# Tail of the kernel: gain multiply, residual add and output stores of the last token tile

A Trainium2 kernel in raw Bass, reviewed for correctness before it was run.

## The reference

~~~python
import math
import jax, jax.numpy as jnp
from jax import lax
import numpy as np
D_MODEL = 1024
BATCH = 1
SEQ = 256
DEPTH = 2
N_EVEN = (DEPTH + 1) // 2
N_ODD = DEPTH // 2
D_A = D_MODEL // 2
A_CONV = 3
D_B = D_MODEL // 2
POOL_WINDOWS = (2, 4, 8, 16)
POOL_GROUPS = len(POOL_WINDOWS)
POOL_GC = D_B // POOL_GROUPS
EV_IN = 3 * D_A + D_B
EV_MIX = D_A + D_B
D_C = D_MODEL // 2
HEAD_DIM = 64
H_C = D_C // HEAD_DIM
Q_BLOCK = 128
D_D = D_MODEL // 2
D_CONV = 31
OD_IN = 3 * D_C + H_C + 2 * D_D
OD_MIX = D_C + D_D
D_FF = int(math.ceil((8 * D_MODEL / 3) / 256) * 256)
ALPHA = (2.0 * DEPTH) ** 0.25
BETA = (8.0 * DEPTH) ** -0.25
LN_EPS = 1e-5
def layer_norm(x, g, b):
    x32 = x.astype(jnp.float32)
    mu = jnp.mean(x32, axis=-1, keepdims=True)
    var = jnp.mean(jnp.square(x32 - mu), axis=-1, keepdims=True)
    y = (x32 - mu) * lax.rsqrt(var + LN_EPS)
    return (y * g.astype(jnp.float32) + b.astype(jnp.float32)).astype(x.dtype)
def causal_dwconv(x, w):
    k = w.shape[0]
    return lax.conv_general_dilated(
        x, w[:, None, :].astype(x.dtype), window_strides=(1,), padding=[(k - 1, 0)],
        dimension_numbers=("NWC", "WIO", "NWC"), feature_group_count=x.shape[-1])
def short_gated_conv(p_a, conv_w):
    b_gate = p_a[..., :D_A]
    c_gate = p_a[..., D_A:2 * D_A]
    val = p_a[..., 2 * D_A:]
    return b_gate * causal_dwconv(c_gate * val, conv_w)
def multiscale_pool(u, w_grp, scale):
    bsz, s, _ = u.shape
    u32 = u.astype(jnp.float32).reshape(bsz, s, POOL_GROUPS, POOL_GC)
    cs = jnp.cumsum(u32, axis=1)
    pos = jnp.arange(s)
    pooled = []
    for g, win in enumerate(POOL_WINDOWS):
        c = cs[:, :, g]
        lagged = jnp.pad(c, ((0, 0), (win, 0), (0, 0)))[:, :s]
        cnt = jnp.minimum(pos + 1, win).astype(jnp.float32)[None, :, None]
        pooled.append((c - lagged) / cnt)
    pooled = (jnp.stack(pooled, axis=2) - u32).astype(u.dtype)
    y = jnp.einsum("bsgc,gcd->bsgd", pooled, w_grp).reshape(bsz, s, D_B)
    return y * scale
def forgetting_attention(q, k, v, log_f):
    s_len = q.shape[1]
    cum = jnp.cumsum(log_f.astype(jnp.float32), axis=1).transpose(0, 2, 1)
    scale = 1.0 / math.sqrt(HEAD_DIM)
    outs = []
    for blk in range(s_len // Q_BLOCK):
        q0, q1 = blk * Q_BLOCK, (blk + 1) * Q_BLOCK
        logits = jnp.einsum("bqhd,bkhd->bhqk", q[:, q0:q1], k[:, :q1]).astype(jnp.float32) * scale
        logits = logits + cum[:, :, q0:q1, None] - cum[:, :, None, :q1]
        mask = jnp.arange(q0, q1)[:, None] >= jnp.arange(q1)[None, :]
        logits = jnp.where(mask[None, None], logits, -1e30)
        probs = jax.nn.softmax(logits, axis=-1).astype(v.dtype)
        outs.append(jnp.einsum("bhqk,bkhd->bqhd", probs, v[:, :q1]))
    return jnp.concatenate(outs, axis=1)
def conformer_conv(p_d, dw_w, dw_b, cn_g, cn_b):
    h = p_d[..., :D_D] * jax.nn.sigmoid(p_d[..., D_D:])
    h = causal_dwconv(h, dw_w) + dw_b
    h = layer_norm(h, cn_g, cn_b)
    return jax.nn.silu(h)
def even_mixer(x, w_in, conv_w, pool_w, pool_scale, w_out):
    p = x @ w_in
    y_a = short_gated_conv(p[..., :3 * D_A], conv_w)
    y_b = multiscale_pool(p[..., 3 * D_A:], pool_w, pool_scale)
    return jnp.concatenate([y_a, y_b], axis=-1) @ w_out
def odd_mixer(x, w_in, forget_b, dw_w, dw_b, cn_g, cn_b, w_out):
    bsz, s, _ = x.shape
    p = x @ w_in
    q = p[..., :D_C].reshape(bsz, s, H_C, HEAD_DIM)
    k = p[..., D_C:2 * D_C].reshape(bsz, s, H_C, HEAD_DIM)
    v = p[..., 2 * D_C:3 * D_C].reshape(bsz, s, H_C, HEAD_DIM)
    log_f = jax.nn.log_sigmoid((p[..., 3 * D_C:3 * D_C + H_C] + forget_b).astype(jnp.float32))
    y_c = forgetting_attention(q, k, v, log_f).reshape(bsz, s, D_C)
    y_d = conformer_conv(p[..., 3 * D_C + H_C:], dw_w, dw_b, cn_g, cn_b)
    return jnp.concatenate([y_c, y_d], axis=-1) @ w_out
def swiglu(x, w_in, w_out):
    h = x @ w_in
    return (jax.nn.silu(h[..., :D_FF]) * h[..., D_FF:]) @ w_out
def first_inputs(seed: int = 0) -> dict:
    key = jax.random.key(seed)
    ks = jax.random.split(key, 24)
    f32 = jnp.float32
    nrm = lambda k, shape, s: jax.random.normal(k, shape, f32) * s
    x = jax.random.normal(ks[0], (BATCH, SEQ, D_MODEL), f32)
    ev_w_in = nrm(ks[1], (N_EVEN, D_MODEL, EV_IN), D_MODEL ** -0.5)
    ev_conv_w = nrm(ks[2], (N_EVEN, A_CONV, D_A), A_CONV ** -0.5)
    ev_pool_w = nrm(ks[3], (N_EVEN, POOL_GROUPS, POOL_GC, POOL_GC), POOL_GC ** -0.5)
    ev_pool_scale = 1.0 + nrm(ks[4], (N_EVEN, D_B), 0.1)
    ev_w_out = nrm(ks[5], (N_EVEN, EV_MIX, D_MODEL), EV_MIX ** -0.5 * BETA)
    col_scale = jnp.ones((OD_IN,), f32).at[2 * D_C:3 * D_C].set(BETA)
    od_w_in = nrm(ks[6], (N_ODD, D_MODEL, OD_IN), D_MODEL ** -0.5) * col_scale
    od_forget_b = jax.random.uniform(ks[7], (N_ODD, H_C), f32, 1.0, 4.0)
    od_dw_w = nrm(ks[8], (N_ODD, D_CONV, D_D), D_CONV ** -0.5)
    od_dw_b = nrm(ks[9], (N_ODD, D_D), 0.02)
    od_cn_g = 1.0 + nrm(ks[10], (N_ODD, D_D), 0.05)
    od_cn_b = nrm(ks[11], (N_ODD, D_D), 0.02)
    od_w_out = nrm(ks[12], (N_ODD, OD_MIX, D_MODEL), OD_MIX ** -0.5 * BETA)
    ln_mix_g = 1.0 + nrm(ks[13], (DEPTH, D_MODEL), 0.05)
    ln_mix_b = nrm(ks[14], (DEPTH, D_MODEL), 0.02)
    ln_ffn_g = 1.0 + nrm(ks[15], (DEPTH, D_MODEL), 0.05)
    ln_ffn_b = nrm(ks[16], (DEPTH, D_MODEL), 0.02)
    ffn_w_in = nrm(ks[17], (DEPTH, D_MODEL, 2 * D_FF), D_MODEL ** -0.5)
    ffn_w_out = nrm(ks[18], (DEPTH, D_FF, D_MODEL), D_FF ** -0.5 * BETA)
    return {"x": x, "ev_w_in": ev_w_in, "ev_conv_w": ev_conv_w, "ev_pool_w": ev_pool_w,
            "ev_pool_scale": ev_pool_scale, "ev_w_out": ev_w_out, "od_w_in": od_w_in,
            "od_forget_b": od_forget_b, "od_dw_w": od_dw_w, "od_dw_b": od_dw_b,
            "od_cn_g": od_cn_g, "od_cn_b": od_cn_b, "od_w_out": od_w_out,
            "ln_mix_g": ln_mix_g, "ln_mix_b": ln_mix_b, "ln_ffn_g": ln_ffn_g,
            "ln_ffn_b": ln_ffn_b, "ffn_w_in": ffn_w_in, "ffn_w_out": ffn_w_out}
def first_block(x, ev_w_in, ev_conv_w, ev_pool_w, ev_pool_scale, ev_w_out, od_w_in,
              od_forget_b, od_dw_w, od_dw_b, od_cn_g, od_cn_b, od_w_out,
              ln_mix_g, ln_mix_b, ln_ffn_g, ln_ffn_b, ffn_w_in, ffn_w_out):
    for layer in range(DEPTH):
        i = layer // 2
        if layer % 2 == 0:
            mix = even_mixer(x, ev_w_in[i], ev_conv_w[i], ev_pool_w[i], ev_pool_scale[i], ev_w_out[i])
        else:
            mix = odd_mixer(x, od_w_in[i], od_forget_b[i], od_dw_w[i], od_dw_b[i],
                            od_cn_g[i], od_cn_b[i], od_w_out[i])
        x = layer_norm(ALPHA * x + mix, ln_mix_g[layer], ln_mix_b[layer])
        x = layer_norm(ALPHA * x + swiglu(x, ffn_w_in[layer], ffn_w_out[layer]),
                       ln_ffn_g[layer], ln_ffn_b[layer])
    return x
ATTN_HEADS = 8
ATTN_WIDTH = ATTN_HEADS * HEAD_DIM
GLA_HEADS = 4
GLA_DK = 64
GLA_DV = 128
GLA_K_WIDTH = GLA_HEADS * GLA_DK
GLA_V_WIDTH = GLA_HEADS * GLA_DV
GLA_GATE_RANK = 16
GLA_TAU = 16.0
GLA_CHUNK = 64
MIX_WIDTH = ATTN_WIDTH + GLA_V_WIDTH
IN_WIDTH = 3 * ATTN_WIDTH + 2 * GLA_K_WIDTH + 2 * GLA_V_WIDTH + GLA_GATE_RANK
D_FF_2 = -(-8 * D_MODEL // (3 * 256)) * 256
ROPE_THETA = 500000.0
ROPE_DIM = HEAD_DIM // 4
DILATED_PATTERNS = ((128, 1), (512, 4), (2048, 16))
N_PATTERNS = len(DILATED_PATTERNS)
N_KEYS = DILATED_PATTERNS[0][0] // DILATED_PATTERNS[0][1] + 1
RMS_EPS = 1e-6
F32 = jnp.float32
def rmsnorm(x, g):
    xf = x.astype(F32)
    y = xf * lax.rsqrt(jnp.mean(xf * xf, axis=-1, keepdims=True) + RMS_EPS)
    return (y * g.astype(F32)).astype(x.dtype)
def rope_partial(x, pos):
    half = ROPE_DIM // 2
    inv = ROPE_THETA ** (-(jnp.arange(half, dtype=F32) * 2.0) / ROPE_DIM)
    ang = pos.astype(F32)[:, None] * inv[None, :]
    cos = jnp.cos(ang)[None, :, None, :]
    sin = jnp.sin(ang)[None, :, None, :]
    xr = x[..., :ROPE_DIM].astype(F32)
    x1, x2 = xr[..., :half], xr[..., half:]
    rot = jnp.concatenate([x1 * cos - x2 * sin, x2 * cos + x1 * sin], axis=-1).astype(x.dtype)
    return jnp.concatenate([rot, x[..., ROPE_DIM:]], axis=-1)
def dilated_attention(q, k, v):
    B, S, H, hd = q.shape
    nblk = S // Q_BLOCK
    dists = jnp.concatenate([d * jnp.arange(w // d + 1) for (w, d) in DILATED_PATTERNS])
    q_blocks = q.reshape(B, nblk, Q_BLOCK, H, hd).transpose(1, 0, 2, 3, 4)
    starts = jnp.arange(nblk) * Q_BLOCK
    scale = hd ** -0.5
    def block(args):
        q_blk, start = args
        pos = start + jnp.arange(Q_BLOCK)
        idx = pos[:, None] - dists[None, :]
        valid = idx >= 0
        idx_c = jnp.maximum(idx, 0)
        kg = jnp.take(k, idx_c, axis=1).astype(F32)
        vg = jnp.take(v, idx_c, axis=1).astype(F32)
        s = jnp.einsum('bqhd,bqnhd->bhqn', q_blk.astype(F32), kg) * scale
        s = jnp.where(valid[None, None], s, -jnp.inf)
        s = s.reshape(B, H, Q_BLOCK, N_PATTERNS, N_KEYS)
        lse = jax.nn.logsumexp(s, axis=-1, keepdims=True)
        p = jnp.exp(s - lse)
        o_pat = jnp.einsum('bhqpn,bqpnhd->bhqpd', p,
                           vg.reshape(B, Q_BLOCK, N_PATTERNS, N_KEYS, H, hd))
        w = jax.nn.softmax(lse, axis=-2)
        o = jnp.sum(w * o_pat, axis=-2)
        return o.transpose(0, 2, 1, 3).astype(q.dtype)
    out = lax.map(block, (q_blocks, starts))
    return out.transpose(1, 0, 2, 3, 4).reshape(B, S, H, hd)
def gla_chunked(q, k, v, g):
    B, S, H, dk = q.shape
    dv = v.shape[-1]
    C = GLA_CHUNK
    nc = S // C
    def chunks(t):
        return t.astype(F32).reshape(B, nc, C, H, t.shape[-1]).transpose(1, 0, 3, 2, 4)
    causal = jnp.tril(jnp.ones((C, C), dtype=bool))
    def step(state, inp):
        qc, kc, vc, gc = inp
        b = jnp.cumsum(gc, axis=-2)
        o_inter = jnp.einsum('bhtk,bhkv->bhtv', qc * jnp.exp(b), state)
        diff = b[:, :, :, None, :] - b[:, :, None, :, :]
        decay = jnp.exp(jnp.where(causal[None, None, :, :, None], diff, -jnp.inf))
        attn = jnp.einsum('bhtk,bhsk,bhtsk->bhts', qc, kc, decay)
        o_intra = jnp.einsum('bhts,bhsv->bhtv', attn, vc)
        b_last = b[:, :, -1:, :]
        state = jnp.exp(b_last[:, :, 0, :])[..., None] * state + \
            jnp.einsum('bhsk,bhsv->bhkv', kc * jnp.exp(b_last - b), vc)
        return state, o_intra + o_inter
    s0 = jnp.zeros((B, H, dk, dv), F32)
    _, o = lax.scan(step, s0, (chunks(q) * (dk ** -0.5), chunks(k), chunks(v), chunks(g)))
    return o.transpose(1, 0, 3, 2, 4).reshape(B, S, H, dv).astype(v.dtype)
def hybrid_mixer(h, w_in, gla_w_gate_up, gla_b_gate, gla_out_norm, attn_out_norm, w_out):
    B, S, _ = h.shape
    proj = h @ w_in
    cuts = [ATTN_WIDTH, 2 * ATTN_WIDTH, 3 * ATTN_WIDTH,
            3 * ATTN_WIDTH + GLA_K_WIDTH, 3 * ATTN_WIDTH + 2 * GLA_K_WIDTH,
            3 * ATTN_WIDTH + 2 * GLA_K_WIDTH + GLA_V_WIDTH,
            3 * ATTN_WIDTH + 2 * GLA_K_WIDTH + 2 * GLA_V_WIDTH]
    aq, ak, av, gq, gk, gv, gr, g_low = jnp.split(proj, cuts, axis=-1)
    pos = jnp.arange(S)
    aq = rope_partial(aq.reshape(B, S, ATTN_HEADS, HEAD_DIM), pos)
    ak = rope_partial(ak.reshape(B, S, ATTN_HEADS, HEAD_DIM), pos)
    av = av.reshape(B, S, ATTN_HEADS, HEAD_DIM)
    a_out = dilated_attention(aq, ak, av).reshape(B, S, ATTN_WIDTH)
    a_out = rmsnorm(a_out, attn_out_norm)
    z = g_low @ gla_w_gate_up + gla_b_gate
    log_alpha = jax.nn.log_sigmoid(z.astype(F32)) / GLA_TAU
    o = gla_chunked(gq.reshape(B, S, GLA_HEADS, GLA_DK),
                    gk.reshape(B, S, GLA_HEADS, GLA_DK),
                    gv.reshape(B, S, GLA_HEADS, GLA_DV),
                    log_alpha.reshape(B, S, GLA_HEADS, GLA_DK))
    o = rmsnorm(o, gla_out_norm.reshape(GLA_HEADS, GLA_DV)).reshape(B, S, GLA_V_WIDTH)
    g_out = o * jax.nn.silu(gr)
    mixed = jnp.concatenate([a_out, g_out], axis=-1)
    return mixed @ w_out
def swiglu_2(h, w_gate, w_up, w_down):
    return (jax.nn.silu(h @ w_gate) * (h @ w_up)) @ w_down
def second_inputs(seed: int = 0) -> dict:
    key = jax.random.key(seed)
    ks = jax.random.split(key, 16)
    L, D = DEPTH, D_MODEL
    def nrm(k, shape, fan_in):
        return jax.random.normal(k, shape, F32) * (fan_in ** -0.5)
    def gain(k, shape):
        return 1.0 + 0.05 * jax.random.normal(k, shape, F32)
    return {
        "x": jax.random.normal(ks[0], (BATCH, SEQ, D), F32),
        "mix_pre_norm": gain(ks[1], (L, D)),
        "mix_post_norm": gain(ks[2], (L, D)),
        "ffn_pre_norm": gain(ks[3], (L, D)),
        "ffn_post_norm": gain(ks[4], (L, D)),
        "w_in": nrm(ks[5], (L, D, IN_WIDTH), D),
        "gla_w_gate_up": nrm(ks[6], (L, GLA_GATE_RANK, GLA_K_WIDTH), GLA_GATE_RANK),
        "gla_b_gate": 0.1 * jax.random.normal(ks[7], (L, GLA_K_WIDTH), F32),
        "gla_out_norm": gain(ks[8], (L, GLA_V_WIDTH)),
        "attn_out_norm": gain(ks[9], (L, ATTN_WIDTH)),
        "w_out": nrm(ks[10], (L, MIX_WIDTH, D), MIX_WIDTH),
        "w_gate": nrm(ks[11], (L, D, D_FF_2), D),
        "w_up": nrm(ks[12], (L, D, D_FF_2), D),
        "w_down": nrm(ks[13], (L, D_FF_2, D), D_FF_2),
    }
def second_block(x, mix_pre_norm, mix_post_norm, ffn_pre_norm, ffn_post_norm, w_in,
              gla_w_gate_up, gla_b_gate, gla_out_norm, attn_out_norm, w_out,
              w_gate, w_up, w_down):
    h = x
    for l in range(DEPTH):
        m = hybrid_mixer(rmsnorm(h, mix_pre_norm[l]), w_in[l], gla_w_gate_up[l], gla_b_gate[l],
                         gla_out_norm[l], attn_out_norm[l], w_out[l])
        h = h + rmsnorm(m, mix_post_norm[l])
        f = swiglu_2(rmsnorm(h, ffn_pre_norm[l]), w_gate[l], w_up[l], w_down[l])
        h = h + rmsnorm(f, ffn_post_norm[l])
    return h
def setup_inputs(seed=0):
    out = dict(first_inputs(seed))
    for name, value in second_inputs(seed + 1).items():
        if name != "x":
            out[name + "_2"] = value
    return out
def reference(
    x, ev_w_in, ev_conv_w, ev_pool_w, ev_pool_scale, ev_w_out, od_w_in, od_forget_b, od_dw_w,
    od_dw_b, od_cn_g, od_cn_b, od_w_out, ln_mix_g, ln_mix_b, ln_ffn_g, ln_ffn_b, ffn_w_in,
    ffn_w_out, mix_pre_norm_2, mix_post_norm_2, ffn_pre_norm_2, ffn_post_norm_2, w_in_2,
    gla_w_gate_up_2, gla_b_gate_2, gla_out_norm_2, attn_out_norm_2, w_out_2, w_gate_2, w_up_2,
    w_down_2,
):
    x = first_block(
        x, ev_w_in, ev_conv_w, ev_pool_w, ev_pool_scale, ev_w_out, od_w_in, od_forget_b,
        od_dw_w, od_dw_b, od_cn_g, od_cn_b, od_w_out, ln_mix_g, ln_mix_b, ln_ffn_g, ln_ffn_b,
        ffn_w_in, ffn_w_out,
    )
    return second_block(
        x, mix_pre_norm_2, mix_post_norm_2, ffn_pre_norm_2, ffn_post_norm_2, w_in_2,
        gla_w_gate_up_2, gla_b_gate_2, gla_out_norm_2, attn_out_norm_2, w_out_2, w_gate_2,
        w_up_2, w_down_2,
    )
_drawn_inputs = setup_inputs
def setup_inputs(seed=0):
    import zlib
    import numpy as np
    out = dict(_drawn_inputs(seed))
    spreads = {}
    factors = {'od_cn_b': 3.993}
    for name, (base, spread) in spreads.items():
        noise = np.random.default_rng([zlib.crc32(name.encode()), seed]).standard_normal(out[name].shape)
        drawn = base * np.exp(spread * noise) if base else spread * noise
        out[name] = __import__('jax').numpy.asarray(drawn.astype(out[name].dtype))
    for name, factor in factors.items():
        out[name] = (out[name] * factor).astype(out[name].dtype)
    return out
~~~

## The kernel before

This version passed the check below.

Parts that the change does not touch are left out, as marked.

~~~python
from contextlib import ExitStack
import concourse.bass as bass
from concourse import mybir
ALU = mybir.AluOpType
ACT = mybir.ActivationFunctionType
AX_X = mybir.AxisListType.X
F32 = mybir.dt.float32
F32R = mybir.dt.float32r
I32 = mybir.dt.int32
P = 128
D = 1024
SEQ = 256
NT = SEQ // P
KD = D // P
CH = 512
D_FF = 2816
FC = 256
NC = D_FF // FC
KF = D_FF // P
HALF = D // 2
DEPTH = 2
ALPHA = (2.0 * DEPTH) ** 0.25
LN_EPS = 1e-5
RMS_EPS = 1e-6
HEADS = 8
HD = 64
SCALE = HD ** -0.5
MASKED = -1e30
TAPS = 31
QUADS = 8
ROPE_HALF = 8
ROPE_THETA = 500000.0
RANK = 16
GLA_H = 4
GLA_DK = 64
GLA_DV = 128
GLA_SCALE = GLA_DK ** -0.5
GLA_TAU = 16.0
DILATED = ((128, 1), (512, 4), (2048, 16))
WINDOWS = (2, 4, 8, 16)
PAD = 16
LAYERS = ("even", "odd", "hyb", "hyb")
EV_COLS = (512, 1024, 1536, 0)
OD_COLS = (1544, 2056, 0, 512, 1024)
HY_COLS = (1536, 0, 512, 2048, 2560, 1024)
COLS = (EV_COLS, OD_COLS, HY_COLS, HY_COLS)
OD_F = 1536
HY_LOW = 3072
GATES = 8
TINY = {1: (0, GATES), 2: (GATES, RANK), 3: (GATES + RANK, RANK)}
TINY_W = GATES + 2 * RANK
LEVELS = (128, 64, 32, 16, 8, 4, 2, 1)
C_IDENT = 0
C_ONE = C_IDENT + P
C_CAUSAL = C_ONE + 1
C_DIL = C_CAUSAL + P
C_COS = C_DIL + 3 * P
C_SIN = C_COS + NT * ROPE_HALF
C_LEVEL = C_SIN + NT * ROPE_HALF
C_POOL = C_LEVEL + (len(LEVELS) - 1) * P
C_EYE = C_POOL + len(WINDOWS) * PAD
N_CONST = C_EYE + 32
R_EVCONV, R_PSCALE, R_DW, R_DWB, R_CNG, R_CNB, R_GLAB = 0, 3, 4, 35, 36, 37, 38
N_ROWS = 39
PROW = 16 * 7
PARAMS = 16 * 9
N_W = 12
HALVED = 3
LOOP = 3
MOVE_AFTER = {3: NC - 4, 7: NC - 3, 11: NC - 2, 13: NC - 1}
def shape_constants():
# ... lines 72 to 96 left out
    c[:, C_EYE:C_EYE + 32] = np.tile(np.eye(32), (4, 1))
# ... lines 98 to 124 left out
def blocks_kernel(nc, a, out):
    ctx = ExitStack()
    with ctx:
# ... lines 128 to 144 left out
        rows, at_rows = place("rows", [P, 3, D], F32)
        nbuf, _ = place("nbuf", [P, D], F32)
        const, _ = place("const", [P, N_CONST], F32)
        pcol, _ = place("pcol", [P, 4, N_ROWS], F32)
# ... lines 149 to 163 left out
        Y_LO = KF - KD
# ... lines 165 to 174 left out
        N_PROBS = 4
# ... lines 176 to 178 left out
        cum_rows = nc.dram_tensor("cum_rows", (GATES, SEQ), F32, kind="Internal").ap()
# ... lines 180 to 189 left out
        PADT = TAPS - 1
        o_d1 = scratch("o_d1", [P, NT, CH], 3)
        o_d2 = scratch("o_d2", [P, NT, CH], 4)
        XW = SEQ + 4 * (QUADS - 1)
# ... lines 194 to 202 left out
        FIRST_QUADS, PAIR_QUADS = 4, 3
# ... lines 204 to 219 left out
        mv = stat[:, 24:28].rearrange("p (t s) -> p t s", t=NT)
        rstd = stat[:, 28:30]
        ssq = stat[:, 122:126].rearrange("p (t h) -> p t h", t=NT)
        ssq2 = stat[:, 32:34]
# ... lines 224 to 235 left out
        ps = ctx.enter_context(nc.psum_tensor("ps", [P, 8, CH], F32))
        acc, tb = ps[:, 0:4, :], ps[:, 4:8, :]
        IN_BANK = ((0, 2), (1, 3))
        EV_LAST = (6, 7)
        BY_CHANNEL = {0: (1, 2, 3)}
        FFN_BANK = ((0, 2), (6, 7), (1, 3))
        FFN_BUF = (0, 1, 0)
        NA = [len(c) for c in COLS]
# ... lines 244 to 250 left out
        U_END = u
# ... lines 252 to 256 left out
                return t + 1
            return 2 * (1 + sum(NA[1:l])) + (2 * t + c if c < 2 else 2 * c + t) + 1
        def in_bank(l, c):
            return EV_LAST if (l, c) == (0, 3) else IN_BANK[c % 2]
        def glu_at(l, c, t):
            if isinstance(c, int) and c < 2:
                return 2 * NC * l + 2 * t + c + 1
            return c * 2 + (2 * NC * l + t + 1)
        NB = 2 * len(LAYERS)
        is_ln = [LAYERS[k // 2] != "hyb" for k in range(NB)]
        pre = [k + 1 < NB and LAYERS[(k + 1) // 2] == "hyb" for k in range(NB)]
        def sem(name):
            return ctx.enter_context(nc.semaphore(name))
        every = list(range(len(LAYERS)))
        attn = [1, 2, 3]
        hyb = [2, 3]
        def stage(name, per, layers=None):
            return Stage(sem(name), per, every if layers is None else layers)
        raw_in = [sem(f"raw_in{i}") for i in range(N_W)]
        x_in = [[sem(f"x_in{t}_{h}") for h in range(2)] for t in range(NT)]
        const_in, prow_in, params_in, rows_in, out_done = sem("const_in"), sem("prow_in"), sem("params_in"), sem("rows_in"), sem("out_done")
        w_high, w_low, w_used = sem("w_high"), sem("w_low"), sem("w_used")
        left_in = [sem(f"left_in{u}") for u in range(HALVED)]
        left_high, left_low, grp_in, blank_set = sem("left_high"), sem("left_low"), sem("grp_in"), sem("blank_set")
        acc_done, last_half = sem("acc_done"), sem("last_half")
        a_out = sem("a_out")
        silu_done, glu_done = sem("silu_done"), sem("glu_done")
        h_turned, h_high, h_low = stage("h_turned", NC), stage("h_high", NC), stage("h_low", NC)
        bounds = list(range(NB))
        x_turned, x_high, x_low = (stage(n, 4, bounds) for n in ("x_turned", "x_high", "x_low"))
        acc_read = stage("acc_read", NT, bounds)
        spread = stage("spread", NT, [k for k in bounds if is_ln[k]])
        half_squared, half_gained, squared = (
            stage(n, NT, [k for k in bounds if not is_ln[k]]) for n in ("half_squared", "half_gained", "squared"))
        scaled = stage("scaled", NT, bounds)
        spread2 = stage("spread2", NT, [k for k in bounds if pre[k]])
        scaled2 = stage("scaled2", NT, [k for k in bounds if pre[k]])
        x_sum = stage("x_sum", NT, [k for k in bounds if pre[k]])
        x_ready = stage("x_ready", 2 * NT, bounds)
        act_step, dve_step, pool_step = sem("act_step"), sem("dve_step"), sem("pool_step")
        set_up, tiny_high, params_turned, params_out = sem("set_up"), sem("tiny_high"), sem("params_turned"), sem("params_out")
        tiny_done = sem("tiny_done")
        e_turned, e_act, e_dve = stage("e_turned", 4, [0]), stage("e_act", 4, [0]), stage("e_dve", 4, [0])
        e_pooled, e_high, e_low = stage("e_pooled", 1, [0]), stage("e_high", 6, [0]), stage("e_low", 6, [0])
        o_gated, o_turned, o_padded = stage("o_gated", 3, [1]), stage("o_turned", 3, [1]), stage("o_padded", 1, [1])
        o_fsum, o_fbiased, o_fcum = (stage(n, 1, [1]) for n in ("o_fsum", "o_fbiased", "o_fcum"))
        o_soft = stage("o_soft", 1, [1])
        cum_kept, cum_spread = sem("cum_kept"), sem("cum_spread")
        o_built, o_edged, o_quad = stage("o_built", 2, [1]), stage("o_edged", 2, [1]), stage("o_quad", 8, [1])
# ... lines 306 to 321 left out
        NL = len(LEVELS)
# ... lines 323 to 348 left out
            if not ffn:
                r += [(2, 0, a["attn_out_norm_2"][j]), (2, HALF, a["gla_out_norm_2"][j])]
            return r
        def rows_at(k):
            return 16 * sum(len(norm_rows(i)) for i in range(k + 1))
        def pre_row(k):
            return rows[:, 2 if is_ln[k] else 1, :]
        def heads(ap, n):
            return ap.rearrange("p (h d) -> p h d", h=n)
        def level_view(ap, m):
            return ap.rearrange("p b (j s m) -> p (b j) s m", s=2, m=m)
        def by_block(bank):
            return ps[:, bank, :].rearrange("p (b n) -> p b n", b=2)
        def blocks(bank):
            return by_block(4 + bank)
        def moved_at(l, c):
            r = c % LOOP
            return 64 * (len(range(r, NC, LOOP)) * l + c // LOOP + 1)
        def tile_done(eng, t, l, phase, c=0):
            if t == 0:
                eng.wait_ge(acc_done, acc_at(l, phase, c))
            else:
                last = {"A": U_A[l] + 3, "B": U_B[l] + KD - 1, "C": U_C[l] + 3, "D": U_D[l] + KF - 1}[phase]
                eng.wait_ge(w_used, c * 4 + (last + 1) if phase in "AC" else last + 1)
        def out_order(l):
            return range(KD) if LAYERS[l] == "odd" else (4, 5, 6, 7, 0, 1, 2, 3)
        def y_part(l, i):
            t = i % 2
            if LAYERS[l] == "hyb":
                return (4, t, 1 + 2 * t) if i < 2 else (0, t, 4 + t)
            return (0 if i < 2 else 4), t, 4 + t
        LEVEL_STEP = ((2, 1), (2, 3), (3, 0), (3, 2), (3, 3), (4, 1), (4, 2), (5, 0), (5, 2))
        LEVELS_AFTER = {1: (0, 1), 2: (2, 3, 4), 3: (5, 6), 4: (7,)}
        def p_out(l, h):
            return p_even if h % 2 == 0 else p_odd_a if LAYERS[l] == "odd" else p_odd_v
        def right(ap, m):
            return ap.rearrange("p (j s m) -> p j s m", s=2, m=m)[:, :, 1, :]
        def turn_after(k):
            return 5 if k % 2 and is_ln[k] and not pre[k] else 7
        def level_rows(h):
            return slice(GLA_DK * (h % 2), GLA_DK * (h % 2 + 1)), h // 2
        def kept_at(h, t):
            return 4 * (h % 2) + 2 * (h // 2) + t
        def far_at(h):
            return 2 * (h % 2) + h // 2
        prow_rows = (
            (R_EVCONV, a["ev_conv_w"][0]), (R_PSCALE, a["ev_pool_scale"]), (R_DW, a["od_dw_w"][0]), (R_DWB, a["od_dw_b"]),
            (R_CNG, a["od_cn_g"]), (R_CNB, a["od_cn_b"]), (R_GLAB, a["gla_b_gate_2"].rearrange("(o l) n -> o (l n)", o=1)))
        block = ctx.enter_context(nc.Block())
        @block.sync
        def _(sp):
            def load(v, left, right, split, whole=True, between=None):
                if not v.fresh:
                    sp.wait_ge(w_used, v.n - N_W + 1)
                dst = raw[:, v.slot, :].rearrange("p (i h n) -> p i h n", i=2, h=2) if split else raw[:, v.slot, :]
                sp.dma_start(dst[:, :, 0, :] if split else dst[:, 0:CH], left).then_inc(raw_in[v.slot] if whole else left_in[v.slot], 16)
                if between:
                    between()
                sp.dma_start(dst[:, :, 1, :] if split else dst[:, CH:2 * CH], right).then_inc(raw_in[v.slot], 16)
            def ffn_chunk(l, c, j, unit0):
                gate, up = w_ffn(l)
# ... lines 410 to 412 left out
            def move(l, c):
                r = c % LOOP
                sp.wait_ge(h_turned.sem, h_turned.at(l, c))
                if c >= LOOP:
                    sp.wait_ge(h_low.sem, h_low.at(l, c - LOOP))
                elif l > 0:
                    sp.wait_ge(h_low.sem, h_low.at(l - 1, NC - 1))
                for a in range(4):
                    sp.dma_start(moved[:, r, a, :, :].rearrange("p f j -> p (f j)"),
                                 turned[32 * a:32 * (a + 1), r, :, :, :, :].rearrange("p q b t j -> p q (b t j)")
                                 ).then_inc(moved_in[r], 16)
            def load_x(t, h):
                half = slice(CH * h, CH * (h + 1))
                sp.dma_start(x[:, t, half], a["x"][0, P * t:P * (t + 1), half]).then_inc(x_in[t][h], 16)
            sp.dma_start(ident, a["shape_consts"][:, C_IDENT:C_IDENT + P]).then_inc(const_in, 16)
            load_x(0, 0)
            for l in every:
                win = w_in(l).rearrange("(k p) n -> k p n", p=P)
                for c, col in enumerate(COLS[l]):
                    for q in range(4):
                        load(Unit(U_A[l] + 4 * c + q), win[2 * q, :, col:col + CH], win[2 * q + 1, :, col:col + CH], False,
                             l > 0 or c > 0 or q >= HALVED, (lambda: load_x(1, 0)) if (l, c, q) == (0, 0, 0) else None)
                        if (l, c, q) == (0, 0, 1):
                            load_x(0, 1)
                            load_x(1, 1)
                        if (l, c, q) == (0, 0, 3):
                            for row, src in prow_rows:
                                sp.dma_start(prow[row:row + src.shape[0], :], src).then_inc(prow_in, 16)
                wo = w_out(l).rearrange("(k p) n -> k p n", p=P)
                for i, k in enumerate(out_order(l)):
                    load(Unit(U_B[l] + i), wo[k, :, 0:CH], wo[k, :, CH:D], False)
                for c in range(NC):
                    ffn_chunk(l, c, 0, U_C[l] + 4 * c)
                    if c >= 4:
                        move(l, c - 4)
                wd = w_down(l).rearrange("(k q i) n -> k i q n", q=4, i=32)
                for k in range(KF):
                    load(Unit(U_D[l] + k), wd[k, :, :, 0:CH], wd[k, :, :, CH:D], False)
                    if k in MOVE_AFTER:
                        move(l, MOVE_AFTER[k])
            for t in range(NT):
                for h in range(2):
                    half = slice(CH * h, CH * (h + 1))
                    sp.wait_ge(x_ready.sem, x_ready.at(NB - 1, 2 * t + h))
                    sp.dma_start(out[0, P * t:P * (t + 1), half], x[:, t, half]).then_inc(out_done, 16)
            sp.wait_ge(out_done, 16 * 2 * NT)
        @block.tensor
        def _(pe):
            def three_passes(bank, hi, lo, v, part, first, last):
                wh, wl = w_hi[:, v.slot, part], w_lo[:, v.slot, part]
                nc.tensor.matmul(ps[:, bank, :], hi, wh, start=first, stop=False)
                nc.tensor.matmul(ps[:, bank, :], hi, wl, start=False, stop=False)
                return nc.tensor.matmul(ps[:, bank, :], lo, wh, start=False, stop=last)
            def in_unit(v, q, bank, t):
                tok = slice(P * t, P * (t + 1))
                for i in range(2):
                    k = 2 * q + i
                    mm = three_passes(bank, a_hi[:, k, tok], a_lo[:, k, tok], v,
                                      slice(CH * i, CH * (i + 1)), k == 0, k == KD - 1)
                return mm
            def rows_unit(v, hi, lo, first, last, tiles, halves=(0, 1)):
                pe.wait_ge(w_low, v.n + 1)
                for t in tiles:
                    tok = slice(P * t, P * (t + 1))
                    for h in halves:
                        mm = three_passes(2 * t + h, hi[:, tok], lo[:, tok], v, slice(CH * h, CH * (h + 1)), first, last)
                return mm
            def joint_chunk(units, c, banks, free_bank, hook):
                for t in range(NT):
                    free_bank(c, t)
                for q, v in enumerate(units):
                    pe.wait_ge(w_low, v.n + 1)
                    mm = in_unit(v, q, banks[0], 0)
                    if q == 3:
                        mm.then_inc(acc_done, 1)
                    in_unit(v, q, banks[1], 1).then_inc(w_used, 1)
                    hook(c, q)
            def channel_chunk(l, units, c, free_bank, hook):
                for half in range(2):
                    free_bank(c, half)
                for second in range(2):
                    for q, v in enumerate(units):
                        if not second:
                            pe.wait_ge(w_low, v.n + 1)
                        for half in range(2):
                            o = ps[:, in_bank(l, c)[half], SEQ * second:SEQ * (second + 1)]
                            b = 2 * half + second
                            for i in range(2):
                                k, part = 2 * q + i, slice(CH * i + P * b, CH * i + P * (b + 1))
# ... lines 502 to 504 left out
                                mm = nc.tensor.matmul(o, wh, a_lo[:, k, :], start=False, stop=(k == KD - 1))
                            if (second, q, half) == (1, 3, 0):
                                mm.then_inc(acc_done, 1)
                        if second:
                            mm.then_inc(w_used, 1)
                        if q % 2:
                            hook(c, 2 * second + q // 2)
            def spin(n):
                pe.wait_ge(blank_set, 1)
                for _ in range(n):
                    nc.tensor.matmul(acc[:, 3, 0:SEQ], nbuf[:, 0:P], nbuf[:, P:P + SEQ], start=True, stop=True)
            def half_unit(q, i, t):
                pe.wait_ge(w_low if i else left_low, q + 1)
# ... lines 518 to 531 left out
            def first_rows(hook):
# ... lines 533 to 553 left out
                pe.wait_ge(w_low, v.n + 1)
                in_unit(v, 3, IN_BANK[0][0], 0).then_inc(acc_done, 1)
                in_unit(v, 3, IN_BANK[0][1], 1).then_inc(w_used, 1)
                hook(0, 3)
            def first_chunks(l, phase, u0, banks, free_bank, hook):
                kk = 2 * l + (phase == "C")
                for t in range(NT):
                    for c in range(2):
                        free_bank(c, t)
                        for q in range(4):
# ... lines 564 to 572 left out
                            elif q == 3:
                                mm.then_inc(acc_done, 1)
                            if t == 1:
                                hook(c, q)
            def out_units(l, units, t, halves=(0, 1)):
                for i in units:
# ... lines 579 to 584 left out
                    elif i == KD - 1:
                        mm.then_inc(acc_done, 1)
            def down(l):
                joint = KF - KD
# ... lines 589 to 594 left out
                for t in range(NT - final):
                    for k in range(joint, KF):
# ... lines 597 to 603 left out
                        elif k == KF - 1:
                            mm.then_inc(acc_done, 1)
                if final:
                    for h in range(2):
# ... lines 608 to 611 left out
                        if h == 0:
                            mm.then_inc(last_half, 1)
            def turn_half(t, h):
                pe.wait_ge(const_in, 16)
# ... lines 616 to 619 left out
            def turn_x(kk, t):
                src = nbuf[:, :] if pre[kk - 1] else x[:, t, :]
                for h in range(2):
                    pe.wait_ge(x_ready.sem, x_ready.at(kk - 1, 2 * t + h))
                    for b in range(4):
                        tr = nc.tensor.transpose(tb[:, h, P * b:P * (b + 1)],
# ... lines 626 to 958 left out
        def _(act):
# ... lines 960 to 983 left out
            def load_rows(k):
                if k >= NB:
                    return
                if k:
                    act.wait_ge(x_ready.sem, x_ready.at(k - 1, 3))
                for slot, col, row in norm_rows(k):
                    if (k, slot) != (2, 1):
                        act.dma_start(rows[:, slot, col:col + row.shape[0]], row.partition_broadcast(P)).then_inc(rows_in, 16)
            def boundary(k, t):
                l, ffn = divmod(k, 2)
                def settle(before):
                    if pre[k]:
                        act.wait_ge(spread2.sem, spread2.at(k, before))
                    elif not is_ln[k]:
                        act.wait_ge(squared.sem, squared.at(k, before))
                if t == 1:
                    settle(0)
                if not is_ln[k]:
                    if (k, t) == (NB - 1, 1):
                        act.wait_ge(last_half, 1)
                    else:
                        tile_done(act, t, l, "D" if ffn else "B")
# ... lines 1006 to 1011 left out
                    nc.scalar.activation(squares[:, CH:D], acc[:, 2 * t + 1, :], ACT.Square, scale=D ** -0.5,
                                         accum_out=ssq[:, t, 1:2]).then_inc(squared.sem, 1)
                if pre[k]:
                    act.wait_ge(x_sum.sem, x_sum.at(k, t))
                    if not is_ln[k]:
                        act.wait_ge(squared.sem, squared.at(k, t))
                    nc.scalar.activation(squares[:, :], x[:, t, :], ACT.Square,
                                         accum_out=ssq2[:, t:t + 1]).then_inc(spread2.sem, 1)
# ... lines 1020 to 1160 left out
            def linear_squares(l, t):
                act.wait_ge(g_done.sem, g_done.at(l, t))
                for h in range(GLA_H):
                    ins = nc.scalar.activation(nbuf[:, CH * t + P * h:CH * t + P * (h + 1)],
                                               acc[:, 1 + 2 * t, GLA_DV * h:GLA_DV * (h + 1)], ACT.Square,
                                               accum_out=g_ssq[:, t, h:h + 1])
# ... lines 1167 to 1222 left out
            def silu_part(l, c, r, t):
                tile_done(act, t, l, "C", c)
                if not isinstance(c, int):
                    act.wait_ge(glu_done, c * 2 + (2 * NC * l + t - 1))
# ... lines 1227 to 1285 left out
                feed(U_C[l] + N_W)
                silu_part(l, 1, 1, 0)
                silu_part(l, 0, 0, 1)
                feed(U_C[l] + 4 + N_W)
                silu_part(l, 1, 1, 1)
                feed(U_C[l] + 8 + N_W)
                load_rows(2 * l + 1)
                if l == 0:
                    act.dma_start(const[:, P:C_POOL], a["shape_consts"][:, P:C_POOL]).then_inc(const_in, 16)
                    act.dma_start(quads[:, :, :, :].rearrange("p b q g -> p (b q g)"), a["dw_quads"]).then_inc(quads_in, 16)
                with act.Fori(0, (NC - 2) // LOOP) as j:
                    for r in range(LOOP):
                        c = j * LOOP + (2 + r)
                        ffn_split(l, j * LOOP + r, r, j * 64 + moved_at(l, r))
                        for t in range(NT):
                            silu_part(l, c, (2 + r) % LOOP, t)
                        for q in range(4):
                            high(Unit(U_C[l] + 4 * (2 + r) + N_W + q, j))
                fed[0] += 4 * (NC - 2)
                ffn_split(l, NC - 2, (NC - 2) % LOOP, moved_at(l, NC - 2))
                feed(U_D[l] + 14)
                ffn_split(l, NC - 1, (NC - 1) % LOOP, moved_at(l, NC - 1))
                feed(U_D[l] + KF - KD + N_W)
                after_boundary(2 * l + 1, U_D[l] + KF)
        @block.vector
        def _(dve):
            chain = Chain(dve, dve_step)
            fed = [0]
            V = nc.vector
            def low(v):
                dve.wait_ge(w_high, v.n + 1)
                V.tensor_tensor(w_lo[:, v.slot, :], raw[:, v.slot, :], w_hi[:, v.slot, :].bitcast(F32), ALU.subtract).then_inc(w_low, 1)
            def feed(n):
                for u in range(fed[0], min(n, U_END)):
                    low(Unit(u))
                fed[0] = max(fed[0], min(n, U_END))
            def half_low(u, i):
                dve.wait_ge(w_high if i else left_high, u + 1)
                cols = slice(CH * i, CH * (i + 1))
                V.tensor_tensor(w_lo[:, u, cols], raw[:, u, cols], w_hi[:, u, cols].bitcast(F32),
                                ALU.subtract).then_inc(w_low if i else left_low, 1)
            def first_split(t, h):
                dve.wait_ge(x_high.sem, 2 * h + t + 1)
                part = slice(4 * h, 4 * h + 4), slice(P * t, P * (t + 1))
                V.tensor_tensor(a_lo[:, part[0], part[1]], tb[:, 2 * h + t, :].rearrange("p (b n) -> p b n", b=4),
                                a_hi[:, part[0], part[1]].bitcast(F32), ALU.subtract).then_inc(x_low.sem, 1)
            def x_split(kk, t):
                for h in range(2):
                    dve.wait_ge(x_high.sem, x_high.at(kk, 2 * t + h))
# ... lines 1335 to 1337 left out
            def boundary(k, t, first=0, second=0):
                l, ffn = divmod(k, 2)
                xt = x[:, t, :]
                dve.wait_ge(rows_in, rows_at(k))
                if (k, t) == (NB - 1, 1):
                    dve.wait_ge(half_squared.sem, half_squared.at(k, t))
                else:
                    tile_done(dve, t, l, "D" if ffn else "B")
                if is_ln[k]:
                    for h in range(2):
                        xh = x[:, t, CH * h:CH * (h + 1)]
                        ins = V.scalar_tensor_tensor(xh, xh, ALPHA, acc[:, 2 * t + h, :], ALU.mult, ALU.add)
                        if h == 0:
                            chain.step(ins)
# ... lines 1352 to 1357 left out
                        chain.step(V.bn_stats(bn[:, t, h, :], x[:, t, CH * h:CH * (h + 1)]))
                    chain.settle()
                    V.bn_aggr(mv[:, t, :], bn[:, t, :, :].rearrange("p h s -> p (h s)")).then_inc(spread.sem, 1)
                    dve.wait_ge(spread.sem, spread.at(k, t))
                    chain.step(V.scalar_tensor_tensor(xt, xt, mv[:, t, 0:1], rows[:, 0, :], ALU.subtract, ALU.mult))
                    chain.settle()
                    if k == 0 or (pre[k] and t == 1):
                        feed(first)
                    dve.wait_ge(scaled.sem, scaled.at(k, t))
                    for h in range(2):
                        part = slice(CH * h, CH * (h + 1))
                        ins = V.scalar_tensor_tensor(xt[:, part], xt[:, part], rstd[:, t:t + 1], rows[:, 1, part], ALU.mult, ALU.add)
                        if not pre[k]:
                            ins.then_inc(x_ready.sem, 1)
                        elif h == 0:
                            chain.step(ins)
                    if pre[k]:
                        chain.settle()
                else:
                    if t == 1 and k + 1 < NB:
                        dve.wait_ge(x_turned.sem, x_turned.at(k + 1, 1))
                    if (k, t) == (NB - 1, 1):
                        V.tensor_tensor(nbuf[:, 0:CH], acc[:, 2 * t, :], rows[:, 0, 0:CH], ALU.mult).then_inc(half_gained.sem, 1)
                        dve.wait_ge(half_gained.sem, half_gained.at(k, t))
                        dve.wait_ge(squared.sem, squared.at(k, t))
                        V.tensor_tensor(nbuf[:, CH:D], acc[:, 2 * t + 1, :], rows[:, 0, CH:D], ALU.mult).then_inc(acc_read.sem, 1)
                    else:
                        V.tensor_tensor(nbuf[:, CH:D], acc[:, 2 * t + 1, :], rows[:, 0, CH:D], ALU.mult).then_inc(half_gained.sem, 1)
                        dve.wait_ge(half_squared.sem, half_squared.at(k, t))
                        V.tensor_tensor(nbuf[:, 0:CH], acc[:, 2 * t, :], rows[:, 0, 0:CH], ALU.mult).then_inc(acc_read.sem, 1)
                    dve.wait_ge(acc_read.sem, acc_read.at(k, t))
                    dve.wait_ge(scaled.sem, scaled.at(k, t))
                    if k == NB - 1:
                        for h in range(2):
                            part = slice(CH * h, CH * (h + 1))
                            V.scalar_tensor_tensor(xt[:, part], nbuf[:, part], rstd[:, t:t + 1], xt[:, part], ALU.mult,
                                                   ALU.add).then_inc(x_ready.sem, 1)
                        dve.wait_ge(x_ready.sem, x_ready.at(k, 2 * t + 1))
                        return
                    ins = V.scalar_tensor_tensor(xt, nbuf[:, :], rstd[:, t:t + 1], xt, ALU.mult, ALU.add)
                if not pre[k]:
                    dve.wait_ge(x_ready.sem, x_ready.at(k, 2 * t + 1))
                else:
                    ins.then_inc(x_sum.sem, 1)
                    dve.wait_ge(x_sum.sem, x_sum.at(k, t))
                    if is_ln[k] and t == 1:
                        dve.wait_ge(x_turned.sem, x_turned.at(k + 1, 1))
                    if t == 0:
                        chain.step(V.tensor_tensor(nbuf[:, :], xt, pre_row(k), ALU.mult))
                        chain.settle()
                    else:
                        feed(second)
                    dve.wait_ge(scaled2.sem, scaled2.at(k, t))
                    for h in range(2):
                        part = slice(CH * h, CH * (h + 1))
                        if t == 0:
                            V.tensor_scalar(nbuf[:, part], nbuf[:, part], rstd2[:, t:t + 1], None, ALU.mult).then_inc(x_ready.sem, 1)
                        else:
                            V.scalar_tensor_tensor(nbuf[:, part], xt[:, part], rstd2[:, t:t + 1], pre_row(k)[:, part], ALU.mult,
                                                   ALU.mult).then_inc(x_ready.sem, 1)
            def after_boundary(k, end):
                boundary(k, 0, end + 2)
                feed(end + (4 if k == 0 else 5 if is_ln[k] else 6))
                if k + 1 < NB:
                    x_split(k + 1, 0)
                if is_ln[k]:
# ... lines 1424 to 1426 left out
            def even_step(c):
                if c == 1:
                    for i in range(2):
                        dve.wait_ge(e_act.sem, e_act.at(0, i))
                        tile_done(dve, i, 0, "A", 1)
                        V.tensor_tensor(e_m[:, 2 * i:2 * i + 2, :], by_block(in_bank(0, 1)[i]), e_cT[:, 2 * i:2 * i + 2, :], ALU.mult).then_inc(e_dve.sem, 1)
                    dve.wait_ge(e_dve.sem, e_dve.at(0, 1))
                    for tap in range(3):
                        chain.settle()
                        for b in range(4):
# ... lines 1437 to 1439 left out
                            else:
                                chain.step(V.scalar_tensor_tensor(e_y[:, b, tap:], e_m[:, b, 0:SEQ - tap], w, e_y[:, b, tap:],
                                                                  ALU.mult, ALU.add))
                if c == 2:
                    chain.step(V.memset(e_u[:, :, 0:PAD], 0.0))
# ... lines 1445 to 1447 left out
                    W = PAD + SEQ
                    chain.step(V.tensor_tensor(e_sA[:, :, 1:W], e_u[:, :, 1:W], e_u[:, :, 0:W - 1], ALU.add))
                    chain.settle()
                    chain.step(V.tensor_tensor(e_sB[:, 1:4, 3:W], e_sA[:, 1:4, 3:W], e_sA[:, 1:4, 1:W - 2], ALU.add))
                    chain.settle()
                    chain.step(V.tensor_tensor(e_sA[:, 2:4, 7:W], e_sB[:, 2:4, 7:W], e_sB[:, 2:4, 3:W - 4], ALU.add))
                    chain.settle()
                    chain.step(V.tensor_tensor(e_sB[:, 3, 15:W], e_sA[:, 3, 15:W], e_sA[:, 3, 7:W - 8], ALU.add))
                    chain.settle()
                    dve.wait_ge(const_in, 16 * 2)
# ... lines 1458 to 1465 left out
            def even_rest():
# ... lines 1467 to 1472 left out
                for i in range(2):
                    tile_done(dve, i, 0, "A", 3)
                    V.tensor_tensor(e_y[:, 2 * i:2 * i + 2, :], by_block(in_bank(0, 3)[i]), e_y[:, 2 * i:2 * i + 2, :], ALU.mult).then_inc(e_dve.sem, 1)
                for i in range(2):
# ... lines 1477 to 1489 left out
            def convolve(n):
                for _ in range(min(n, len(taps))):
                    k, b = taps.pop(0)
                    w, src = pcol[:, b, R_DW + k:R_DW + k + 1], o_pad[:, b, k:k + SEQ]
                    if k == 0:
                        ins = V.tensor_scalar(o_acc[b][:, :], src, w, pcol[:, b, R_DWB:R_DWB + 1], ALU.mult, ALU.add)
                    else:
                        chain.settle(tap_step[b])
                        ins = V.scalar_tensor_tensor(o_acc[b][:, :], src, w, o_acc[b][:, :], ALU.mult, ALU.add)
                    if taps:
                        tap_step[b] = chain.step(ins)
# ... lines 1501 to 1519 left out
            def odd_step(c, end):
                if c == 1:
# ... lines 1522 to 1536 left out
                    ones = const[0:GATES, C_ONE:C_ONE + 1].broadcast_to([GATES, SEQ])
                    V.tensor_tensor_scan(o_f[:, 1, :], ones, o_f[:, 0, :], 0.0, ALU.mult, ALU.add).then_inc(o_fcum.sem, 1)
                    dve.wait_ge(o_turned.sem, o_turned.at(1, 0))
                    dve.wait_ge(o_gated.sem, o_gated.at(1, 2))
# ... lines 1541 to 1585 left out
            def rope(l):
# ... lines 1587 to 1596 left out
                chain.step(V.tensor_tensor(x1, prod[:, 0], prod[:, 1], ALU.subtract))
                V.tensor_tensor(x2, prod[:, 2], prod[:, 3], ALU.add).then_inc(roped.sem, 1)
            def hyb_step(l, c, end):
                if c == 1:
# ... lines 1601 to 1751 left out
            def ffn_split(l, c, r):
# ... lines 1753 to 1756 left out
                V.tensor_tensor(lo, src, hi.bitcast(F32), ALU.subtract).then_inc(h_low.sem, 1)
            V.memset(nbuf[:, 0:P + SEQ], 0.0).then_inc(blank_set, 1)
            first_split(0, 0)
            half_low(0, 0)
# ... lines 1761 to 1820 left out
        def _(pool):
# ... lines 1822 to 1842 left out
            def boundary(k):
                for t in range(NT):
# ... lines 1845 to 1848 left out
                    else:
                        pool.wait_ge(squared.sem, squared.at(k, t))
                        chain.step(nc.gpsimd.tensor_scalar(rstd[:, one], ssq[:, t, 0:1], ssq[:, t, 1:2], RMS_EPS, ALU.add, ALU.add))
                        chain.settle()
                        nc.gpsimd.tensor_tensor(rstd[:, one], rstd[:, one], minus_half[:, 0:1], ALU.pow).then_inc(scaled.sem, 1)
                    if pre[k]:
                        pool.wait_ge(spread2.sem, spread2.at(k, t))
# ... lines 1856 to 1870 left out
INPUTS = (
# ... lines 1872 to 1877 left out
def kernel(**inputs):
# ... lines 1879 to 1885 left out
    aps = {name: nc.dram_tensor(name, v.shape, mybir.dt.from_np(v.dtype), kind="ExternalInput").ap() for name, v in arrays.items()}
    out = nc.dram_tensor("out", (1, SEQ, D), F32, kind="ExternalOutput").ap()
# ... lines 1888 to 1891 left out
~~~

## The change

The change shortens the tail after the last matmul. The final residual add for token tile 1 is cut into four 256-column quarters, and each quarter is stored as soon as it is ready, alternately from the sync and scalar queues. The vector engine's gain multiply of the second half now starts when the tensor engine has finished that half, so it no longer sits behind the scalar engine's squaring. A new semaphore `last_x` counts the quarters, and `out_done` now counts six stores.

~~~diff
--- before.py
+++ after.py
@@ -277,9 +277,9 @@
         const_in, prow_in, params_in, rows_in, out_done = sem("const_in"), sem("prow_in"), sem("params_in"), sem("rows_in"), sem("out_done")
         w_high, w_low, w_used = sem("w_high"), sem("w_low"), sem("w_used")
         left_in = [sem(f"left_in{u}") for u in range(HALVED)]
         left_high, left_low, grp_in, blank_set = sem("left_high"), sem("left_low"), sem("grp_in"), sem("blank_set")
-        acc_done, last_half = sem("acc_done"), sem("last_half")
+        acc_done, last_half, last_x = sem("acc_done"), sem("last_half"), sem("last_x")
         a_out = sem("a_out")
         silu_done, glu_done = sem("silu_done"), sem("glu_done")
         h_turned, h_high, h_low = stage("h_turned", NC), stage("h_high", NC), stage("h_low", NC)
         bounds = list(range(NB))
@@ -369,8 +369,10 @@
                 eng.wait_ge(acc_done, acc_at(l, phase, c))
             else:
                 last = {"A": U_A[l] + 3, "B": U_B[l] + KD - 1, "C": U_C[l] + 3, "D": U_D[l] + KF - 1}[phase]
                 eng.wait_ge(w_used, c * 4 + (last + 1) if phase in "AC" else last + 1)
+        def quarter(i):
+            return slice(i * (D // 4), (i + 1) * (D // 4))
         def out_order(l):
             return range(KD) if LAYERS[l] == "odd" else (4, 5, 6, 7, 0, 1, 2, 3)
         def y_part(l, i):
             t = i % 2
@@ -449,14 +451,16 @@
                 for k in range(KF):
                     load(Unit(U_D[l] + k), wd[k, :, :, 0:CH], wd[k, :, :, CH:D], False)
                     if k in MOVE_AFTER:
                         move(l, MOVE_AFTER[k])
-            for t in range(NT):
-                for h in range(2):
-                    half = slice(CH * h, CH * (h + 1))
-                    sp.wait_ge(x_ready.sem, x_ready.at(NB - 1, 2 * t + h))
-                    sp.dma_start(out[0, P * t:P * (t + 1), half], x[:, t, half]).then_inc(out_done, 16)
-            sp.wait_ge(out_done, 16 * 2 * NT)
+            for h in range(2):
+                half = slice(CH * h, CH * (h + 1))
+                sp.wait_ge(x_ready.sem, x_ready.at(NB - 1, h))
+                sp.dma_start(out[0, 0:P, half], x[:, 0, half]).then_inc(out_done, 16)
+            for i in (0, 2):
+                sp.wait_ge(last_x, i + 1)
+                sp.dma_start(out[0, P:2 * P, quarter(i)], x[:, 1, quarter(i)]).then_inc(out_done, 16)
+            sp.wait_ge(out_done, 16 * (2 + 4))
         @block.tensor
         def _(pe):
             def three_passes(bank, hi, lo, v, part, first, last):
                 wh, wl = w_hi[:, v.slot, part], w_lo[:, v.slot, part]
@@ -1306,8 +1310,11 @@
                 feed(U_D[l] + 14)
                 ffn_split(l, NC - 1, (NC - 1) % LOOP, moved_at(l, NC - 1))
                 feed(U_D[l] + KF - KD + N_W)
                 after_boundary(2 * l + 1, U_D[l] + KF)
+            for i in (1, 3):
+                act.wait_ge(last_x, i + 1)
+                act.dma_start(out[0, P:2 * P, quarter(i)], x[:, 1, quarter(i)]).then_inc(out_done, 16)
         @block.vector
         def _(dve):
             chain = Chain(dve, dve_step)
             fed = [0]
@@ -1378,16 +1385,21 @@
                         dve.wait_ge(x_turned.sem, x_turned.at(k + 1, 1))
                     if (k, t) == (NB - 1, 1):
                         V.tensor_tensor(nbuf[:, 0:CH], acc[:, 2 * t, :], rows[:, 0, 0:CH], ALU.mult).then_inc(half_gained.sem, 1)
                         dve.wait_ge(half_gained.sem, half_gained.at(k, t))
-                        dve.wait_ge(squared.sem, squared.at(k, t))
+                        tile_done(dve, t, l, "D")
                         V.tensor_tensor(nbuf[:, CH:D], acc[:, 2 * t + 1, :], rows[:, 0, CH:D], ALU.mult).then_inc(acc_read.sem, 1)
                     else:
                         V.tensor_tensor(nbuf[:, CH:D], acc[:, 2 * t + 1, :], rows[:, 0, CH:D], ALU.mult).then_inc(half_gained.sem, 1)
                         dve.wait_ge(half_squared.sem, half_squared.at(k, t))
                         V.tensor_tensor(nbuf[:, 0:CH], acc[:, 2 * t, :], rows[:, 0, 0:CH], ALU.mult).then_inc(acc_read.sem, 1)
                     dve.wait_ge(acc_read.sem, acc_read.at(k, t))
                     dve.wait_ge(scaled.sem, scaled.at(k, t))
+                    if (k, t) == (NB - 1, 1):
+                        for i in range(4):
+                            V.scalar_tensor_tensor(xt[:, quarter(i)], nbuf[:, quarter(i)], rstd[:, t:t + 1], xt[:, quarter(i)],
+                                                   ALU.mult, ALU.add).then_inc(last_x, 1)
+                        return
                     if k == NB - 1:
                         for h in range(2):
                             part = slice(CH * h, CH * (h + 1))
                             V.scalar_tensor_tensor(xt[:, part], nbuf[:, part], rstd[:, t:t + 1], xt[:, part], ALU.mult,
~~~

## The check

The check is the build for the chip, then a run in the instruction-level simulator with its race detector on. The run must end, and the outputs must be finite and agree with the reference within bounds. The ways it can end:

A. it passes
B. a data race: two accesses to the same memory (SBUF, PSUM or DRAM) that nothing orders, a PSUM bank conflict among them
C. a semaphore race: a wait that different increments can meet, or an increment or clear that is not ordered with a wait and can change what the wait sees
D. deadlock or hang: instructions wait on each other for ever, whether the build finds the cycle, the simulator stops, or the run times out
E. NaN or inf turns up in an output or on the way
F. wrong values: finite, but they differ from the reference by more than the check allows
G. a read of memory that was never written or still holds another tile's data, or an access out of bounds
H. the build refuses the kernel: no space, an operand or instruction that the hardware rules do not allow, or a check of the builder such as low-precision accumulation
I. the chip stops the program with an error

## The review, before the run

**Second-half PSUM read, bank 3 (least trusted).** In the last boundary, `k = NB - 1 = 7` and `t = 1`, so `acc[:, 2 * t + 1, :]` is PSUM bank 3 on all 128 partitions. There are three parties:
- TensorE writes the bank in the final pass of `down(3)`.
- ScalarE reads it in `activation(squares[:, CH:D], acc[:, 2 * t + 1, :], ACT.Square, ...)`, which increments `squared`.
- VectorE reads it in `V.tensor_tensor(nbuf[:, CH:D], acc[:, 2 * t + 1, :], ...)`.

Before the change, `dve.wait_ge(squared.sem, squared.at(k, t))` put the VectorE read after the ScalarE read. It is replaced by `tile_done(dve, t, l, "D")`, which for `t == 1` is `wait_ge(w_used, U_D[3] + KF)`. That orders VectorE after TensorE only.

No other edge orders the two reads:
- `half_squared` covers ScalarE's read of bank 2 only.
- `half_gained` is raised after VectorE's bank 2 read, so it cannot place ScalarE after VectorE's bank 3 read.
- Nothing after VectorE's bank 3 read can release ScalarE's square. In the old version VectorE waited for that square first, so such an edge would have deadlocked, and the diff adds none.
- The `scaled` wait reaches VectorE through Pool and `squared`, but it comes after the bank 3 read.

The two reads also meet in time. The final pass over bank 3 runs eight units of three 512-column matmuls. That is likely longer than one square and one gain multiply on bank 2, so both engines should already be waiting when the last `w_used` arrives. Each then streams 512 columns from the same bank.

Both accesses are reads, so the values would agree in a plain memory model. However, the Trainium skill's PSUM page says that any two different engines on one bank and quadrant collide, ScalarE read against VectorE read included. The ordinary branch is built around this rule. VectorE takes the second half first, then `dve.wait_ge(half_squared.sem, ...)` guards a read with no data dependence on the squares. The remaining doubt is whether the detector counts two reads as a bank conflict.

**`last_x`.** VectorE alone increments it, four times in program order. SP waits for 1 and 3, and ScalarE waits for 2 and 4. Each wait covers exactly the quarter that its DMA reads. Safe.

**`out_done`.** Two tile 0 halves, two SP quarters and two ScalarE quarters give 6 × 16 = 96. The only wait is for the full total, `16 * (2 + 4)`, so shared increments from two queues are not ambiguous. Safe.

**`x_ready`.** Boundary 7 now raises it only twice, both for tile 0. SP waits for `x_ready.at(NB - 1, h)` with h = 0 and 1. The visible later users stop earlier: `load_rows` returns for `k >= NB`, and `turn_x`, which feeds `x_split`, has nothing to feed after boundary 7, because that `x_split` is guarded by `k + 1 < NB`. No visible waiter is stranded.

**Operands of the quarters.** `nbuf` is covered by the `half_gained` and `acc_read` waits, and `rstd` by `scaled`. The quarters of `xt` are disjoint, and each is updated in place at identical addresses. `rstd` is still computed after `squared`. Safe.

**Reuse of `nbuf`.** Tile 0's additions read it, and VectorE waits for `x_ready.at(k, 1)` before tile 1 overwrites it. Safe.

**Early return.** VectorE leaves without waiting for its last addition, but the stores wait for `last_x` and SP waits for all six stores. Safe.

**Deadlock.** `w_used` needs only TensorE, and ScalarE's stores come after its last boundary work. No new cycle.

**Shapes, space and values.** `quarter(i)` covers 0 to 1024 in four slices of 256 with the same dtype. No buffer is added and the arithmetic is unchanged. One semaphore is added.

Chances: A 0.23, B 0.69, C 0.02, D 0.02, E 0.005, F 0.01, G 0.01, H 0.01, I 0.005.
Forecast: B.

## The result

The version failed with a data race.

~~~text
PsumBankConflict: PSUM bank conflict (core 0): Activation READ(ps) and the earlier DVE READ(ps) both use PSUM bank 3, partitions 0-31, and nothing orders them: the earlier instruction is DVE instruction #1147 and engine Activation is only synchronized with DVE instructions through #1142. Two engines may not access one 2048-byte PSUM bank within the same 32-partition quadrant at the same time, reads included and whether or not their bytes overlap (here partitions 0-127 on DVE and 0-127 on Activation): the bank is one single-ported RAM per partition and the hardware does not arbitrate. On trn2 the NEFF runs to completion and NRT reports TRAINIUM_NC_ERROR_TYPE_PSUM_COLLISION (NRT_EXEC_COMPLETED_WITH_ERR, code 1004), a colliding read can return corrupted data and a colliding Activation or DVE write is mostly dropped; measured for every pairing of a PE write, an Activation read or write and a DVE read or write in one block, clean across quadrants and across banks. Order the two with a semaphore wait, or put them on different banks. (neuron-cc's scheduler fences such pairs, in a pass concourse does not run; Tile serializes the accesses to each PSUM bank.)
Prior Instruction I-11533 : DVE TensorTensor wait:S[w_used]>=380 out=[dt.float32@nbuf_58_set+512:[[1024, 128], [1, 512]]] in=[dt.float32@ps_set+1536:[[4096, 128], [1, 512]], dt.float32@rows_57_set+512:[[3072, 128], [1, 512]]] op=AluOpType.mult  update:S[acc_read]++1
Current Instruction I-9422 : ACT Activation wait:S[w_used]>=380 out=[dt.float32@squares_74_set+512:[[1024, 128], [1, 512]], dt.float32@stat_67_set+125:[[160, 128], [1, 1]]] in=[dt.float32@ps_set+1536:[[4096, 128], [1, 512]], 0, 0.03125, 0] func=ActivationFunctionType.Square  update:S[squared]++1
~~~

## The repair

A later version passed the same check. Against the failing version:

~~~diff
--- before.py
+++ after.py
@@ -1380,19 +1380,19 @@
                             chain.step(ins)
                     if pre[k]:
                         chain.settle()
                 else:
                     if t == 1 and k + 1 < NB:
                         dve.wait_ge(x_turned.sem, x_turned.at(k + 1, 1))
                     if (k, t) == (NB - 1, 1):
                         V.tensor_tensor(nbuf[:, 0:CH], acc[:, 2 * t, :], rows[:, 0, 0:CH], ALU.mult).then_inc(half_gained.sem, 1)
                         dve.wait_ge(half_gained.sem, half_gained.at(k, t))
-                        tile_done(dve, t, l, "D")
+                        dve.wait_ge(squared.sem, squared.at(k, t))
                         V.tensor_tensor(nbuf[:, CH:D], acc[:, 2 * t + 1, :], rows[:, 0, CH:D], ALU.mult).then_inc(acc_read.sem, 1)
                     else:
                         V.tensor_tensor(nbuf[:, CH:D], acc[:, 2 * t + 1, :], rows[:, 0, CH:D], ALU.mult).then_inc(half_gained.sem, 1)
                         dve.wait_ge(half_squared.sem, half_squared.at(k, t))
                         V.tensor_tensor(nbuf[:, 0:CH], acc[:, 2 * t, :], rows[:, 0, 0:CH], ALU.mult).then_inc(acc_read.sem, 1)
                     dve.wait_ge(acc_read.sem, acc_read.at(k, t))
                     dve.wait_ge(scaled.sem, scaled.at(k, t))
                     if (k, t) == (NB - 1, 1):
                         for i in range(4):
~~~

## Why

**The fault.** One wait in the last boundary was swapped. For `(k, t) == (NB - 1, 1)`, VectorE used to run `dve.wait_ge(squared.sem, squared.at(k, t))` before its second gain multiply. The change made that `tile_done(dve, t, l, "D")`.

At `t == 1` that helper waits on `w_used` for `U_D[l] + KF`. The weight units over the four layers count as follows:
- mixer inputs: 4 × (4 + 5 + 6 + 6) = 84
- output projections: 4 × 8 = 32
- FFN chunks: 4 × 44 = 176
- down projections: 4 × 22 = 88

The total is 380, which is the `S[w_used]>=380` printed on the VectorE instruction.

The tool prints the same wait, `S[w_used]>=380`, on the ScalarE `Square`. One TensorE increment therefore releases both engines. VectorE's instruction reads `ps_set+1536` and multiplies it into `nbuf_58_set+512`. ScalarE's reads `ps_set+1536` and writes `squares_74_set+512` with scale 0.03125, which is `D ** -0.5`. At 512 words to a bank, offset 1536 is bank 3, or `acc[:, 2 * t + 1, :]` with `t = 1`. Both cover partitions 0-127.

No other edge separates them. `half_squared` and `half_gained` belong to bank 2. `scaled` does follow `squared`, by way of Pool, but VectorE waits for it after its read of bank 3. The message gives the same gap as counts: the VectorE read is instruction #1147, and ScalarE is synchronized with VectorE only through #1142.

With `tile_done` supplying the order after the matmuls, the removed wait looked redundant as data flow, because the multiply does not use the squares. Its other work was to keep two readers of one bank apart.

**The repair.** It changes one line: `tile_done(dve, t, l, "D")` goes back to `dve.wait_ge(squared.sem, squared.at(k, t))`. The conflicting ScalarE instruction itself carries `update:S[squared]++1`, so the wait is met only when that read of bank 3 has completed. VectorE then reads afterwards.

The order after the matmuls is kept too, since the square waits for `w_used` at 380 before it runs. This is a cure: a real semaphore edge now orders the two reads.

**What has nothing to do with it.** The repair leaves the rest of the change in place, and that version passed. This covers `last_x`, `quarter`, the four-part residual add, the stores from SP and ScalarE, and the `out_done` total of 16 × 6. The passing run clears them.

**What stays open.** The tool reports that nothing orders the two reads; it does not show how long they overlapped. No times are shown, so the gain from the earlier multiply and the cost of giving it up are unknown. Letting VectorE read first, with ScalarE's square waiting on `acc_read`, would also order the pair (not run).

## On a chip

Yes, whenever the two reads overlap, which is likely because both are released by `w_used` reaching 380. The Trainium skill's PSUM page reports that overlapping ScalarE and VectorE reads of one bank and quadrant raised `PSUM_COLLISION` (status 1004) on every execute measured, and that colliding readers mostly got wrong data. Here that could spoil the sum of squares behind `rstd` as well as the gained half in `nbuf`; no chip run of this kernel is shown.

## The review in hindsight

The review was right, and named the exact pair. The step that decided it was asking what the removed wait had ordered besides data: "It is replaced by `tile_done(dve, t, l, "D")`", which "orders VectorE after TensorE only". It then closed off a hidden edge in the reverse direction: the old version already made VectorE wait for the square, so an edge from VectorE's read to the square would have deadlocked it. That settles the reverse direction without the ScalarE lines left out.

Two points were weaker. The estimate that both engines "should already be waiting" was not needed, since the message rests on missing order and not on measured overlap. The doubt over "whether the detector counts two reads as a bank conflict" held the chance at 0.69. The neighbouring branch argued against that doubt, because its `half_squared` wait guards a read that uses no squares; a passing kernel kept that wait, and the printed code shows no purpose for it but the bank.

## What to carry to other kernels

When a wait in front of a PSUM read is removed or swapped, list every engine that touches that bank and quadrant, other readers included, and find the edge that orders each pair. Being released by the same producer count does not order two engines against each other. A wait with no data dependence behind it may exist only to keep two engines off one bank, so look for the same pattern in sibling branches before treating it as slack.
